# A change to a kernel

A Trainium2 kernel in raw Bass for eight cores. Each change is traced through the code before it is run; then its result is given, and at the end why.

## The reference

~~~python
import jax, jax.numpy as jnp
from jax import lax
D_MODEL = 2048
BATCH = 4
SEQ = 2048
DEPTH = 2
DEC_BATCH = 128
DEC_SEQ = 1
D_MIX_A = D_MODEL // 2
A_HEADS = 8
A_HEAD_DIM = D_MIX_A // A_HEADS
CHUNK = 128
D_MIX_B = D_MODEL // 2
POOL_WINDOWS = (2, 4, 8, 16)
POOL_GROUPS = 4
POOL_GROUP_DIM = D_MIX_B // POOL_GROUPS
POOL_BUF = 15
D_MIX_C = D_MODEL // 2
CONV_WIDTH = 31
CONV_BUF = CONV_WIDTH - 1
N_BRANCH = 3
N_IN = 2 * D_MIX_A + D_MIX_B + 2 * D_MIX_C + N_BRANCH * D_MODEL
D_FF = ((8 * D_MODEL // 3 + 255) // 256) * 256
LN_EPS = 1e-5
def layer_norm(x, g, b):
    xf = x.astype(jnp.float32)
    mu = jnp.mean(xf, axis=-1, keepdims=True)
    xc = xf - mu
    var = jnp.mean(xc * xc, axis=-1, keepdims=True)
    y = xc * lax.rsqrt(var + LN_EPS) * g.astype(jnp.float32) + b.astype(jnp.float32)
    return y.astype(x.dtype)
def chunk_spatial_mix(v, ws, bs):
    b, t, c = v.shape
    n_chunks = -(-t // CHUNK)
    pad = n_chunks * CHUNK - t
    vp = jnp.pad(v, ((0, 0), (0, pad), (0, 0))).reshape(b, n_chunks, CHUNK, A_HEADS, A_HEAD_DIM)
    causal = jnp.tril(jnp.ones((CHUNK, CHUNK), dtype=bool))
    wm = jnp.where(causal[None], ws, 0).astype(v.dtype)
    s = jnp.einsum('hij,bcjhd->bcihd', wm, vp) + jnp.transpose(bs)[None, None, :, :, None]
    return s.reshape(b, n_chunks * CHUNK, c)[:, :t]
def multiscale_pool(xb, prefix, w_group, scale):
    b, t, _ = xb.shape
    p_len = prefix.shape[1]
    ext = jnp.concatenate([prefix, xb], axis=1)
    extf = ext.astype(jnp.float32)
    cs = jnp.pad(jnp.cumsum(extf, axis=1), ((0, 0), (1, 0), (0, 0)))
    pos = jnp.arange(p_len, p_len + t)
    parts = []
    for g, w in enumerate(POOL_WINDOWS):
        lo = jnp.maximum(pos - w + 1, 0)
        cnt = (pos - lo + 1).astype(jnp.float32)
        sl = slice(g * POOL_GROUP_DIM, (g + 1) * POOL_GROUP_DIM)
        win = cs[:, pos + 1, sl] - cs[:, lo, sl]
        parts.append(win / cnt[None, :, None])
    pooled = (jnp.concatenate(parts, axis=-1) - extf[:, p_len:]).astype(xb.dtype)
    pg = pooled.reshape(b, t, POOL_GROUPS, POOL_GROUP_DIM)
    mixed = jnp.einsum('btgc,gcd->btgd', pg, w_group).reshape(b, t, D_MIX_B)
    return mixed * scale, ext[:, -POOL_BUF:]
def causal_depthwise_conv(c, prefix, w_dw, b_dw):
    ext = jnp.concatenate([prefix, c], axis=1)
    out = lax.conv_general_dilated(
        ext, w_dw[:, None, :].astype(ext.dtype), window_strides=(1,), padding='VALID',
        dimension_numbers=('NWC', 'WIO', 'NWC'), feature_group_count=D_MIX_C)
    return out + b_dw, ext[:, -CONV_BUF:]
def decoder_layer(x, pool_prefix, conv_prefix, alpha,
                  w_in, b_in, a_ln_g, a_ln_b, a_ws, a_bs, w_a_out,
                  b_w_group, b_scale, w_b_out,
                  c_w_dw, c_b_dw, c_ln_g, c_ln_b, w_c_out,
                  w_out, ln1_g, ln1_b, w_ffn_up, w_ffn_down, ln2_g, ln2_b):
    h = jnp.einsum('btd,dn->btn', x, w_in) + b_in
    s1 = 2 * D_MIX_A
    s2 = s1 + D_MIX_B
    s3 = s2 + 2 * D_MIX_C
    h_a, h_b, h_c, h_g = h[..., :s1], h[..., s1:s2], h[..., s2:s3], h[..., s3:]
    u, v = jnp.split(jax.nn.gelu(h_a, approximate=False), 2, axis=-1)
    v = layer_norm(v, a_ln_g, a_ln_b)
    y_a = jnp.einsum('btc,cd->btd', u * chunk_spatial_mix(v, a_ws, a_bs), w_a_out)
    pooled, pool_rows = multiscale_pool(h_b, pool_prefix, b_w_group, b_scale)
    y_b = jnp.einsum('btc,cd->btd', pooled, w_b_out)
    c_val, c_gate = jnp.split(h_c, 2, axis=-1)
    conv, conv_rows = causal_depthwise_conv(c_val * jax.nn.sigmoid(c_gate), conv_prefix, c_w_dw, c_b_dw)
    y_c = jnp.einsum('btc,cd->btd', jax.nn.silu(layer_norm(conv, c_ln_g, c_ln_b)), w_c_out)
    gates = jax.nn.sigmoid(h_g).reshape(h_g.shape[:-1] + (N_BRANCH, D_MODEL))
    merged = gates[..., 0, :] * y_a + gates[..., 1, :] * y_b + gates[..., 2, :] * y_c
    mix = jnp.einsum('btc,cd->btd', merged, w_out)
    x = layer_norm(alpha * x + mix, ln1_g, ln1_b)
    f_gate, f_up = jnp.split(jnp.einsum('btd,df->btf', x, w_ffn_up), 2, axis=-1)
    ffn = jnp.einsum('btf,fd->btd', jax.nn.silu(f_gate) * f_up, w_ffn_down)
    x = layer_norm(alpha * x + ffn, ln2_g, ln2_b)
    return x, pool_rows, conv_rows, v
def setup_inputs(seed: int = 0) -> dict:
    key = jax.random.key(seed)
    ks = jax.random.split(key, 26)
    beta = (8.0 * DEPTH) ** -0.25
    def nrm(k, shape, scale):
        return jax.random.normal(k, shape, jnp.float32) * scale
    def gain(k, shape):
        return 1.0 + nrm(k, shape, 0.02)
    L = DEPTH
    return {
        "x_prompt": nrm(ks[0], (BATCH, SEQ, D_MODEL), 1.0),
        "x_sample": nrm(ks[1], (DEC_BATCH, DEC_SEQ, D_MODEL), 1.0),
        "state_pool": nrm(ks[2], (L, DEC_BATCH, POOL_BUF, D_MIX_B), 1.0),
        "state_conv": nrm(ks[3], (L, DEC_BATCH, CONV_BUF, D_MIX_C), 1.0),
        "w_in": nrm(ks[4], (L, D_MODEL, N_IN), D_MODEL ** -0.5),
        "b_in": nrm(ks[5], (L, N_IN), 0.02),
        "a_ln_g": gain(ks[6], (L, D_MIX_A)),
        "a_ln_b": nrm(ks[7], (L, D_MIX_A), 0.02),
        "a_ws": nrm(ks[8], (L, A_HEADS, CHUNK, CHUNK), 0.5 * CHUNK ** -0.5),
        "a_bs": 1.0 + nrm(ks[9], (L, A_HEADS, CHUNK), 0.1),
        "w_a_out": nrm(ks[10], (L, D_MIX_A, D_MODEL), beta * D_MIX_A ** -0.5),
        "b_w_group": nrm(ks[11], (L, POOL_GROUPS, POOL_GROUP_DIM, POOL_GROUP_DIM), POOL_GROUP_DIM ** -0.5),
        "b_scale": 1.0 + nrm(ks[12], (L, D_MIX_B), 0.1),
        "w_b_out": nrm(ks[13], (L, D_MIX_B, D_MODEL), beta * D_MIX_B ** -0.5),
        "c_w_dw": nrm(ks[14], (L, CONV_WIDTH, D_MIX_C), CONV_WIDTH ** -0.5),
        "c_b_dw": nrm(ks[15], (L, D_MIX_C), 0.02),
        "c_ln_g": gain(ks[16], (L, D_MIX_C)),
        "c_ln_b": nrm(ks[17], (L, D_MIX_C), 0.02),
        "w_c_out": nrm(ks[18], (L, D_MIX_C, D_MODEL), beta * D_MIX_C ** -0.5),
        "w_out": nrm(ks[19], (L, D_MODEL, D_MODEL), beta * D_MODEL ** -0.5),
        "ln1_g": gain(ks[20], (L, D_MODEL)),
        "ln1_b": nrm(ks[21], (L, D_MODEL), 0.02),
        "w_ffn_up": nrm(ks[22], (L, D_MODEL, 2 * D_FF), D_MODEL ** -0.5),
        "w_ffn_down": nrm(ks[23], (L, D_FF, D_MODEL), beta * D_FF ** -0.5),
        "ln2_g": gain(ks[24], (L, D_MODEL)),
        "ln2_b": nrm(ks[25], (L, D_MODEL), 0.02),
    }
def reference(x_prompt, x_sample, state_pool, state_conv,
              w_in, b_in, a_ln_g, a_ln_b, a_ws, a_bs, w_a_out,
              b_w_group, b_scale, w_b_out,
              c_w_dw, c_b_dw, c_ln_g, c_ln_b, w_c_out,
              w_out, ln1_g, ln1_b, w_ffn_up, w_ffn_down, ln2_g, ln2_b):
    alpha = (2.0 * DEPTH) ** 0.25
    n_prompt = x_prompt.shape[0]
    yp = x_prompt
    ys = x_sample
    pool_p, conv_p, pool_s, conv_s, v_s = [], [], [], [], []
    for l in range(DEPTH):
        lw = (w_in[l], b_in[l], a_ln_g[l], a_ln_b[l], a_ws[l], a_bs[l], w_a_out[l],
              b_w_group[l], b_scale[l], w_b_out[l],
              c_w_dw[l], c_b_dw[l], c_ln_g[l], c_ln_b[l], w_c_out[l],
              w_out[l], ln1_g[l], ln1_b[l], w_ffn_up[l], w_ffn_down[l], ln2_g[l], ln2_b[l])
        pool0 = jnp.zeros((n_prompt, 0, D_MIX_B), yp.dtype)
        conv0 = jnp.zeros((n_prompt, CONV_BUF, D_MIX_C), yp.dtype)
        yp, pr, cr, _ = decoder_layer(yp, pool0, conv0, alpha, *lw)
        ys, ps, cs, vs = decoder_layer(ys, state_pool[l].astype(ys.dtype), state_conv[l].astype(ys.dtype), alpha, *lw)
        pool_p.append(pr)
        conv_p.append(cr)
        pool_s.append(ps)
        conv_s.append(cs)
        v_s.append(vs)
    new_pool_prompt = jnp.stack(pool_p, axis=0)
    new_conv_prompt = jnp.stack(conv_p, axis=0)
    new_pool_sample = jnp.stack(pool_s, axis=0)
    new_conv_sample = jnp.stack(conv_s, axis=0)
    new_chunk_v_sample = jnp.stack(v_s, axis=0)
    return (yp, ys, new_pool_prompt, new_conv_prompt, new_pool_sample, new_conv_sample, new_chunk_v_sample)
~~~

## The kernel

This version passes the check below. Parts that the changes do not touch are left out, as marked.

~~~python
import numpy as np
from contextlib import ExitStack
import concourse.bass as bass
import concourse.mybir as mybir
from concourse.bass_utils import run_bass_kernel_spmd
F32 = mybir.dt.float32
BF16 = mybir.dt.bfloat16
AF = mybir.ActivationFunctionType
ALU = mybir.AluOpType
AX = mybir.AxisListType
D = 2048
NIN = 11264
DFF = 5632
DEPTH = 2
# ... lines 15 to 26 left out
PV_WDW = 120
# ... lines 28 to 30 left out
        self.sem = stack.enter_context(nc.semaphore(name))
        self.name = name
        self.n = 0
        self.after = {}
        self.known = known
    def up(self, *key, by=1):
        self.n += by
        assert key not in self.after, (self.name, key)
        self.after[key] = self.n
        return by
    def at(self, *key):
        if self.known is None:
            return 1
        return self.known["sig", self.name][key]
# ... lines 45 to 48 left out
    def wait_ge(self, sig, value):
        if self.seen.get(sig.name, 0) < value:
            self.seen[sig.name] = value
            self.engine.wait_ge(sig.sem, value)
# ... lines 53 to 65 left out
        before = self.order[i - self.size] if i >= self.size else None
# ... lines 67 to 80 left out
        self.before = {}
# ... lines 82 to 139 left out
def packed_panels():
    keys = [key[1:] for key in panel_loads() if key[0] == 0 and key[1] not in ("sp", "sc", "ln")]
    return {key: n for n, key in enumerate(keys)}
PACKED = packed_panels()
def emit(nc, known):
    def din(name, shape):
        return nc.dram_tensor(name, list(shape), F32, kind="ExternalInput").ap()
    def dout(name, shape):
        return nc.dram_tensor(name, list(shape), F32, kind="ExternalOutput").ap()
    xin = din("xin", [NTOK, D])
    xinT = din("xinT", [D, NTOK])
    maskd = din("mask", [128, 1])
    invcd = din("invc", [128, 64])
    identd = din("ident", [128, 128])
    causd = din("causT", [128, 128])
    causHd = din("causH", [128, 30])
    seld = din("sel", [128, 4, 128])
    st_pool = din("st_pool", [DEPTH, 16, 15, 1024])
    st_conv = din("st_conv", [DEPTH, 16, 30, 1024])
    st_poolT = din("st_poolT", [DEPTH, 128, 8, 16, 15])
    st_convT = din("st_convT", [DEPTH, 128, 8, 16, 30])
    wpk = din("wpk", [DEPTH, len(PACKED), 128, 4096])
    b_wg = din("b_w_group", [DEPTH, 4, 256, 256])
    pvec = din("pvec", [DEPTH, 128, PV_N])
# ... lines 164 to 169 stand in the diff
    yp = dout("yp", [1024, D])
    ys = dout("ys", [16, D])
    o_pool_p = dout("o_pool_p", [DEPTH, 15, 1024])
    o_conv_p = dout("o_conv_p", [DEPTH, 30, 1024])
# ... lines 174 to 179 stand in the diff
            return st.enter_context(nc.sbuf_tensor(name, list(shape), dt))
        wsl = [sb(f"wsl{i}", [128, 4096], BF16) for i in range(5)]
        xT = sb("xT", [128, 16, NTOK], BF16)
        x = sb("x", [128, 9, D])
        big = sb("big", [128, 8560])
# ... lines 185 to 190 stand in the diff
        wmT = sb("wmT", [128, 8, 128], BF16)
        wmH = sb("wmH", [128, 8, 30], BF16)
        wdg = sb("wdg", [16, 8, 16], BF16)
        mask = sb("mask_s", [128, 1])
        epsT = sb("epsT", [128, 1])
        invc = sb("invc_s", [128, 64])
        stats = [sb(f"stats{i}", [128, 32]) for i in range(10)]
        gtail = sb("gtail", [128, 8, 46])
        hbtail = sb("hbtail", [128, 8, 31])
        poolS = sb("poolS", [128, 8, 16])
        convS = sb("convS", [128, 8, 16])
        gsig = [sb(f"gsig{i}", [128, 367]) for i in range(3)]
        sqb = [sb(f"sq{i}", [128, 357]) for i in range(2)]
        tmp = sb("tmp", [128, 1088])
        ps = [st.enter_context(nc.psum_tensor(f"ps{i}", [128, 512], F32)) for i in range(8)]
        psb = [p.bitcast(BF16) for p in ps]
        def part(base, off, shape, dt=F32):
            n = 1
            for s_ in shape[1:]:
                n *= s_
            if dt == F32:
                ap = base[:, off // 4:off // 4 + n]
            else:
                ap = base.bitcast(BF16)[:, off // 2:off // 2 + n]
            if len(shape) == 3:
                ap = ap.rearrange("p (a b) -> p a b", b=shape[2])
# ... lines 217 to 225 stand in the diff
        hbx = [part(xf_, A1 + i * 4276, [128, 1069]) for i in range(2)]
        ptA = part(xf_, A1 + 8552, [128, 1069])
        ptB = part(xf_, A1 + 12828, [128, 1069])
        cact = part(xf_, A1, [128, 8, 1070], BF16)
        awf = part(xf_, A2, [128, 8, 128])
        caus = part(xf_, A2 + 4096, [128, 128])
        awH = part(xf_, A2 + 4608, [128, 8, 30])
        causH = part(xf_, A2 + 5568, [128, 30])
        w00 = part(xf_, A2 + 5688, [128, 8])
        rst = part(xf_, A2 + 5720, [128, 512])
        rres = part(xf_, A2 + 7768, [128, 512])
        rmid = part(xf_, A2 + 9816, [128, 512], BF16)
        bmix = part(xf_, A2, [128, 8, 1070], BF16)
        vbf = part(xf_, A3, [128, 10, 1024], BF16)
        macc = part(xf_, A3, [128, 2, 1070])
        conv = part(big, 0, [128, 8, 1070])
        rowbuf = [part(big, i * 4096, [128, 1024]) for i in range(2)]
        merged = part(big, 0, [128, 16, 1070], BF16)
        hT = merged
        xb16 = part(tmp, 0, [128, 2048], BF16)
        WG = part(tmp, 0, [128, 8, 256], BF16)
        meanb = part(tmp, 0, [128, 357])
        rstdb = part(tmp, 1428, [128, 357])
# ... lines 249 to 252 left out
        def spread(ap, *dims):
            return bass.AP(ap.tensor, ap.offset, [list(ap.ap[0])] + [list(d) for d in dims])
        signals = {}
        def signal(name):
            s = Signal(nc, st, name, known)
            signals[name] = s
            return s
        cst = signal("cst_loaded")
# ... lines 261 to 266 left out
        xst = [signal(f"x{t}_stored") for t in range(9)]
# ... lines 268 to 271 left out
        full = signal("psum_full")
# ... lines 273 to 284 left out
        hb = signal("hbx_made")
        pl = signal("pooled_made")
        bm = signal("bmix_made")
# ... lines 288 to 294 stand in the diff
        var = signal("conv_var_made")
        cstd = signal("conv_std_made")
        cn = signal("conv_normalised")
# ... lines 298 to 319 left out
        def _(pe):
# ... lines 321 to 342 left out
            def transposes(l, at, t):
                R = rows_of(0 if at == "in" else l, t)
                W.wait_ge(consts, consts.at("identb"))
                W.wait_ge(xb, xb.at(l, at, t))
                for half in range(2):
                    b = open_bank("tr", l, at, t, half)
                    for kk in range(8):
                        k = half * 8 + kk
                        ins = pe.transpose(psb[b][:, kk * 128:kk * 128 + R], xb16[0:R, k * 128:(k + 1) * 128], identb[0:R, 0:R])
# ... lines 352 to 361 left out
            def b_block(l, ch, i):
                c0, n = BB[l][i]
                need_xT(l, "in", c0, n)
                need_panel(l, "b", ch // 2)
                matmuls(panel(16, 256, l, "b", ch // 2), 16, ch % 2 * 128, xT, c0, n, "hb", l, ch, i)
                if i == 2 and ch % 2:
# ... lines 368 to 379 stand in the diff
                W.wait_ge(pl, pl.at(l, 2 * g + 1))
                for dd in range(2):
                    for i, (c0, n) in enumerate(FB[l]):
                        matmuls(WG[:, 2 * g:2 * g + 2, :], 2, dd * 128, pooled, c0, n, "bm", l, 2 * g + dd, i)
            def branches_cb(l):
# ... lines 385 to 387 left out
                else:
# ... lines 389 to 398 left out
                    b_block(l, 0, 1)
                    transposes(l, "in", 8)
# ... lines 401 to 415 stand in the diff
                pool_mix(l, 3)
            def conv_stats(l, j):
# ... lines 418 to 420 left out
                for ch in range(8):
                    W.wait_ge(cv, cv.at(l, ch, 2))
                    W.wait_ge(cvs, cvs.at(l, ch))
                    ins = pe.matmul(ps[b][:, 0:n], lhsT=ones32[:, :], rhs=conv[:, ch, c0:c0 + n], start=ch == 0, stop=ch == 7)
                ins.then_inc(full.sem, full.up("sum", l, j))
                b = open_bank("sumsq", l, j)
                for ch in range(8):
                    W.wait_ge(sqs, sqs.at(l, j, ch))
                    ins = pe.matmul(ps[b][:, 0:n], lhsT=ones32[:, :], rhs=squares[ch % 5][:, 0:n], start=ch == 0, stop=ch == 7)
                    ins.then_inc(full.sem, full.up("sumsq", l, j, ch))
            def v_tile(l, at, c0, R):
                for hh in range(2):
                    b = open_bank("v", l, at, hh)
                    pe.matmul(ps[b][0:R, 0:512], lhsT=sel[:, hh, 0:R], rhs=row[:, 0:512], start=True, stop=False)
                    for k in range(16):
                        need_panel(l, "v", hh, k // 8)
                        ins = pe.matmul(ps[b][0:R, 0:512], lhsT=xT[:, k, c0:c0 + R],
# ... lines 438 to 483 left out
            def branch_a(l):
# ... lines 485 to 504 left out
                W.wait_ge(glx, glx.at(l, 7))
# ... lines 506 to 511 left out
            def merge(l):
                for dp in range(8):
                    for bi in BRANCHES:
                        src = (uT, bmix, cact)[bi]
# ... lines 516 to 529 left out
            def out_tile(l, db, t):
                R = rows_of(l, t)
# ... lines 532 to 540 left out
            def down_tile(l, j, db, t):
                R = rows_of(l, t)
# ... lines 543 to 596 left out
            W.wait_ge(cst, cst.at("all"))
# ... lines 598 to 604 left out
        def _(act):
            W = Waiter(act)
            def cast_x(l, at, t):
                order = (at, t) == ("mid", 0) or (at, t) == ("in", 0)
                R = rows_of(0 if at == "in" else l, t)
# ... lines 610 to 617 left out
            def evict_xT(l, at, t):
                R = rows_of(0 if at == "in" else l, t)
                for half in range(2):
                    W.wait_ge(full, full.at("tr", l, at, t, half))
                    src = psb[banks.of("tr", l, at, t, half)][:, 0:1024].rearrange("p (k c) -> p k c", c=128)[:, :, 0:R]
                    act.copy(out=xT[:, half * 8:half * 8 + 8, t * 128:t * 128 + R],
                             in_=src).then_inc(xTs.sem, xTs.up(l, at, t, half))
                    banks.give(xTs, "tr", l, at, t, half)
            def std(l, at, t):
                R = rows_of(l, t) if at != "v" else 16 if t == 8 else 128
# ... lines 628 to 644 left out
            def hb_evict(l, ch, i):
# ... lines 646 to 651 left out
                elif l:
                    for t in (2, 3):
                        W.wait_ge(xst[t], xst[t].at(0))
# ... lines 655 to 670 left out
            def conv_evict(l, ch):
                bias = PV(l, PV_CBD + ch)
                for i, (q0, n) in enumerate(QB[l]):
                    W.wait_ge(full, full.at("cv", l, ch, i))
                    b = ps[banks.of("cv", l, ch, i)]
                    m = 30 if q0 == 0 else 0
                    if m:
                        act.activation(out=conv[:, ch, COL_H:COL_E], in_=b[:, 0:30], func=AF.Identity, bias=bias, scale=1.0)
                    act.activation(out=conv[:, ch, q0 + m - 30:q0 + n - 30], in_=b[:, m:n], func=AF.Identity, bias=bias,
                                   scale=1.0).then_inc(cv.sem, cv.up(l, ch, i))
                    banks.give(cv, "cv", l, ch, i)
            def pool_mix_evict(l, g):
                W.wait_ge(mixw, mixw.at(l))
                if l:
                    for t in (4, 5, 6):
                        W.wait_ge(xst[t], xst[t].at(0))
# ... lines 687 to 693 left out
            def branches_cb(l):
# ... lines 695 to 697 left out
                else:
# ... lines 699 to 714 left out
                    cast_x(l, "in", 8)
                    hb_evict(l, 0, 1)
                    evict_xT(l, "in", 8)
# ... lines 718 to 732 stand in the diff
                pool_mix_evict(l, 3)
            def gelu_v(l, n, at, R):
                for hh in range(2):
# ... lines 736 to 741 left out
                    act.activation(out=vraw[n % 2][0:R, hh * 512:hh * 512 + 512], in_=ps[banks.of("v", l, at, hh)][0:R, 0:512],
                                   func=AF.Gelu).then_inc(vr.sem, vr.up(l, at, hh))
                    banks.give(vr, "v", l, at, hh)
            def conv_squares(l, j):
                c0, n = FB[l][j]
                W.wait_ge(gx, gx.at("cval", l, 7, 2))
                for ch in range(8):
                    W.wait_ge(cvs, cvs.at(l, ch))
                    W.wait_ge(cv, cv.at(l, ch, 2))
                    if ch >= 5:
                        W.wait_ge(full, full.at("sumsq", l, j, ch - 5))
                    elif j:
                        W.wait_ge(full, full.at("sumsq", l, j - 1, 7))
                    elif l:
# ... lines 756 to 778 left out
            def copy_rows(l, n, i, kind):
                W.wait_ge(ca, ca.at(l, 2, 7))
                for half in range(2):
                    W.wait_ge(full, full.at("rows", l, kind, half))
                    act.copy(out=rowbuf[i][0:n, half * 512:half * 512 + 512],
                             in_=ps[banks.of("rows", l, kind, half)][0:n, 0:512]).then_inc(tev.sem, tev.up(l, kind, half))
# ... lines 785 to 858 left out
            W.wait_ge(cst, cst.at("all"))
# ... lines 860 to 866 left out
        def _(dve):
            W = Waiter(dve)
            def stepped(ins):
                ins.then_inc(step.sem, step.up(step.n))
                W.wait_ge(step, step.n)
# ... lines 872 to 884 left out
            def ln_row(l, at, t):
                R = rows_of(l, t)
# ... lines 887 to 896 left out
            def evict_x(l, at, t, db, first, sig, *key):
                R = rows_of(l, t)
# ... lines 899 to 901 left out
                if first:
                    ins = dve.scalar_tensor_tensor(out=xs, in0=xs, scalar=ALPHA, in1=p, op0=ALU.mult, op1=ALU.add)
                else:
                    ins = dve.tensor_tensor(out=xs, in0=xs, in1=p, op=ALU.add)
                ins.then_inc(sig.sem, sig.up(*key))
                banks.give(sig, *key)
            def x_stats(l, at, t, dbs, sig):
                R = rows_of(l, t)
# ... lines 910 to 926 left out
            def states(l):
                W.wait_ge(*slot_loads[l, "sp"])
                st3 = slotf[slots.of(l, "sp")][:, 0:1920].rearrange("p (c b k) -> p c b k", c=8, k=15)
                if l:
                    for t in (3, 4):
                        W.wait_ge(xst[t], xst[t].at(0))
                for g, w in enumerate(POOL_W):
                    for ch in (2 * g, 2 * g + 1):
                        if w > 2:
                            ins = dve.reduce_sum(out=poolS[:, ch, :], in_=st3[:, ch, :, 16 - w:15], axis=AX.X)
                        else:
                            ins = dve.tensor_copy(out=poolS[:, ch, :], in_=st3[:, ch, :, 14])
                stepped(ins)
                slots.give(step, l, "sp")
                for half in range(2):
                    W.wait_ge(*slot_loads[l, "sc", half])
                    st4 = slotf[slots.of(l, "sc", half)][:, 0:1920].rearrange("p (c b k) -> p c b k", c=4, k=30)
                    for c4 in range(4):
                        ch = half * 4 + c4
                        wcol = PV_WDW + ch * 31
                        w3 = spread(pv[:, l, wcol:wcol + 30], [0, 16], [1, 30])
                        t3 = (ptA, ptB)[ch % 2][:, 0:480].rearrange("p (b k) -> p b k", k=30)
                        stepped(dve.tensor_tensor(out=t3, in0=st4[:, c4, :, :], in1=w3, op=ALU.mult))
                        if c4 == 3:
                            slots.give(step, l, "sc", half)
                        stepped(dve.reduce_sum(out=convS[:, ch, :], in_=t3, axis=AX.X))
# ... lines 953 to 955 left out
            def glu_block(l, ch, i):
                c0, n = BB[l][i]
                g = gsig[(gs.at("cg", l, ch, i) - 1) % 3]
                G = glu[ch % 2]
                bias = PV(l, PV_BIN + 24 + ch)
# ... lines 961 to 967 stand in the diff
                if i == 2:
                    if l:
# ... lines 970 to 981 left out
                if i == 2:
                    lo = 0 if l == 0 else 30
                    W.wait_ge(gx, gx.n)
                    dve.tensor_scalar(out=G[:, lo:60], in0=G[:, lo:60], scalar1=mask[:, 0:1], scalar2=None,
                                      op0=ALU.mult).then_inc(glx.sem, glx.up(l, ch))
            def conv_sample(l, ch):
                W.wait_ge(sts, sts.at(l))
# ... lines 989 to 1002 stand in the diff
                w = POOL_W[g]
                lo = 0 if l == 0 else 30
# ... lines 1005 to 1007 left out
                elif l:
                    for t in (1, 2, 4):
                        W.wait_ge(xst[t], xst[t].at(0))
                stepped(dve.tensor_scalar(out=B[:, lo:45], in0=B[:, lo:45], scalar1=mask[:, 0:1], scalar2=None, op0=ALU.mult))
                cur = B
                off = lo
                for sh, dst in [(1, ptA), (2, ptB), (4, ptA), (8, ptB)][:g + 1]:
                    no = off + sh
                    stepped(dve.tensor_tensor(out=dst[:, no:1069], in0=cur[:, no:1069], in1=cur[:, off:1069 - sh], op=ALU.add))
                    cur = dst
                    off = no
                P = pooled[:, ch % 2, :]
# ... lines 1020 to 1024 left out
                stepped(dve.tensor_tensor(out=cur[:, 45:61], in0=cur[:, 45:61], in1=invc[:, g * 16:g * 16 + 16], op=ALU.mult))
# ... lines 1026 to 1028 left out
                stepped(dve.tensor_tensor(out=poolS[:, ch, :], in0=poolS[:, ch, :], in1=hnew, op=ALU.add))
                dve.scalar_tensor_tensor(out=P[:, COL_S:COL_H], in0=poolS[:, ch, :], scalar=1.0 / w, in1=hnew, op0=ALU.mult,
                                         op1=ALU.subtract).then_inc(pl.sem, pl.up(l, ch))
# ... lines 1032 to 1042 stand in the diff
                    ln_row(0, "ln2", 6)
                    ln_row(0, "ln2", 7)
# ... lines 1045 to 1051 stand in the diff
                mix_weights(l)
# ... lines 1053 to 1064 stand in the diff
                for hh in range(2):
                    W.wait_ge(vr, vr.at(l, at, hh))
                    ins = ln_stats(l, "v", at, R, [(hh, vraw[n % 2][0:R, hh * 512:hh * 512 + 512])])
                stepped(ins)
                ln_mean(l, "v", at, R, 2)
            def v_norm(l, n, at, R):
                src = vraw[n % 2][0:R, :]
                W.wait_ge(vgl, vgl.at(l))
                ln_scale(l, "v", at, R, src, vgb[0:R, 0, :])
                ins = dve.scalar_tensor_tensor(out=src if at == 8 else vbf[0:R, at, :], in0=src, scalar=stats[at][0:R, 26:27],
                                               in1=vgb[0:R, 1, :], op0=ALU.mult, op1=ALU.add)
                ins.then_inc(lnd.sem, lnd.up(l, "v", at))
                if at == 8:
                    W.wait_ge(lnd, lnd.n)
                    dve.tensor_copy(out=vbf[0:R, 8, :], in_=src).then_inc(vb.sem, vb.up(l, 8))
            def conv_mean(l, j):
                n = FB[l][j][1]
                W.wait_ge(full, full.at("sum", l, j))
                stepped(dve.tensor_scalar(out=meanb[:, 0:n], in0=ps[banks.of("sum", l, j)][:, 0:n], scalar1=1.0 / 1024,
                                          scalar2=None, op0=ALU.mult))
                banks.give(step, "sum", l, j)
                stepped(dve.tensor_tensor(out=rstdb[:, 0:n], in0=meanb[:, 0:n], in1=meanb[:, 0:n], op=ALU.mult))
                W.wait_ge(full, full.at("sumsq", l, j, 7))
                dve.scalar_tensor_tensor(out=rstdb[:, 0:n], in0=ps[banks.of("sumsq", l, j)][:, 0:n], scalar=1.0 / 1024,
                                         in1=rstdb[:, 0:n], op0=ALU.mult, op1=ALU.subtract).then_inc(var.sem, var.up(l, j))
                banks.give(var, "sumsq", l, j)
            def conv_norm(l, j):
                c0, n = FB[l][j]
                for ch in range(8):
                    c = conv[:, ch, c0:c0 + n]
                    ins = dve.tensor_tensor(out=c, in0=c, in1=meanb[:, 0:n], op=ALU.subtract)
# ... lines 1096 to 1111 left out
            def mix_tail(l):
                for kind, c0, n in (("mix_s", COL_S, 16), ("mix_h", COL_H, 30))[:2 - l]:
                    for hh in range(2):
                        W.wait_ge(full, full.at(kind, l, hh))
                        dst = uT[:, hh * 4:hh * 4 + 4, c0:c0 + n]
                        src = ps[banks.of(kind, l, hh)][:, 0:4 * n].rearrange("p (h c) -> p h c", c=n)
                        dve.tensor_tensor(out=dst, in0=src, in1=dst, op=ALU.mult).then_inc(mx.sem, mx.up(l, kind, hh))
                        banks.give(mx, kind, l, hh)
            def branch_a(l):
                vt = v_tiles(l)
                if l:
                    for t in (6, 7, 8):
                        W.wait_ge(xst[t], xst[t].at(0))
# ... lines 1125 to 1206 left out
            W.wait_ge(cst, cst.at("all"))
            dve.tensor_copy(out=identb[:], in_=ident[:]).then_inc(consts.sem, consts.up("identb"))
# ... lines 1209 to 1224 left out
        def _(pool):
# ... lines 1226 to 1244 left out
            def xT_piece(i):
                c0, n = (BB[0] + ((COL_F, 68),))[i]
                src = xinT.rearrange("(k p) n -> p k n", p=128)[:, :, c0:c0 + n]
                pool.dma_start(out=xT[:, :, c0:c0 + n], in_=src).then_inc(xTl[i].sem, xTl[i].up("all", by=16))
            for key in panel_loads():
# ... lines 1250 to 1259 left out
                if key == (0, "b", 0):
                    xT_piece(3)
                    pool.dma_start(out=sel[:, :, :], in_=seld).then_inc(sell.sem, sell.up("all", by=16))
                if key[1:] == ("c", 2):
                    if key[0]:
                        W.wait_ge(full, full.at("tr", 1, "in", 8, 1))
                    for g in range(4):
                        pool.dma_start(out=WG[:, 2 * g:2 * g + 2, :], in_=b_wg[key[0], g].rearrange("(c p) d -> p c d", p=128)
                                       ).then_inc(wgl.sem, wgl.up(key[0], g, by=16))
        @block.sync
        def _(sp):
            W = Waiter(sp)
            def mix_consts(l):
                if l:
                    W.wait_ge(xb, xb.at(l, "in", 5))
                    for t in (4, 5):
                        W.wait_ge(xst[t], xst[t].at(0))
                sp.dma_start(out=awf, in_=awsT[l].rearrange("p (h i) -> p h i", i=128)).then_inc(lc.sem, lc.up(l, 0, by=16))
                sp.dma_start(out=caus, in_=causd).then_inc(lc.sem, lc.up(l, 1, by=16))
                sp.dma_start(out=awH, in_=awsHd[l].rearrange("p (h i) -> p h i", i=30)).then_inc(lc.sem, lc.up(l, 2, by=16))
                sp.dma_start(out=causH, in_=causHd).then_inc(lc.sem, lc.up(l, 3, by=16))
                sp.dma_start(out=w00, in_=aw00[l].partition_broadcast(128)).then_inc(lc.sem, lc.up(l, 4, by=16))
                sp.dma_start(out=rst, in_=rowst[l]).then_inc(lc.sem, lc.up(l, 5, by=16))
            def store_rows(l):
                for half in range(2):
                    cols = slice(half * 512, half * 512 + 512)
                    W.wait_ge(tev, tev.at(l, "c", half))
                    sp.dma_start(out=o_conv_p[l][:, cols], in_=rowbuf[0][0:30, cols]).then_inc(rows.sem, rows.up(l, "cp", half, by=16))
                    sp.dma_start(out=o_conv_s[l][:, 29, cols], in_=rowbuf[0][30:46, cols]
                                 ).then_inc(rows.sem, rows.up(l, "cn", half, by=16))
                for half in range(2):
                    cols = slice(half * 512, half * 512 + 512)
                    W.wait_ge(tev, tev.at(l, "b", half))
# ... lines 1293 to 1306 stand in the diff
                sp.dma_start(out=o_v_s[l], in_=vraw[0][0:16, :]).then_inc(vstored.sem, vstored.up(l, by=16))
                store_rows(l)
                W.wait_ge(gx, gx.at("br", l, 7, 0, 1, 2))
                for t in range(9):
                    R = rows_of(l, t)
                    src = xkeep if l else xin
                    if l:
                        W.wait_ge(xst[t], xst[t].at(0))
                    sp.dma_start(out=x[0:R, t, :], in_=src[t * 128:t * 128 + R, :]).then_inc(xld[t].sem, xld[t].up(l, by=16))
                for t in range(9):
                    R = rows_of(l, t)
                    W.wait_ge(lnd, lnd.at(l, "ln2", t))
                    dst = xkeep[t * 128:t * 128 + R, :] if l == 0 else ys if t == 8 else yp[t * 128:t * 128 + 128, :]
                    sp.dma_start(out=dst, in_=x[0:R, t, :]).then_inc(xst[t].sem, xst[t].up(l, by=16))
            for t in range(9):
                W.wait_ge(xst[t], xst[t].at(1))
# ... lines 1323 to 1329 left out
def build_program():
    known = None
    for _ in range(2):
        nc = bass.Bass("TRN2", target_bir_lowering=False)
# ... lines 1334 to 1336 left out
def _prep_inputs(inp):
    f = lambda a: np.ascontiguousarray(np.asarray(a, dtype=np.float32))
    xp = f(inp["x_prompt"])
    xs = f(inp["x_sample"])
    sp = f(inp["state_pool"])
    sc = f(inp["state_conv"])
    b_in = f(inp["b_in"])
    L = DEPTH
    pvec = np.zeros((L, 128, PV_N), np.float32)
    fm = lambda v: v.reshape(L, -1, 128).transpose(0, 2, 1)
    pvec[:, :, PV_BIN:PV_BIN + 88] = fm(b_in)
    pvec[:, :, PV_BSC:PV_BSC + 8] = fm(f(inp["b_scale"]))
    pvec[:, :, PV_CBD:PV_CBD + 8] = fm(f(inp["c_b_dw"]))
    pvec[:, :, PV_CLG:PV_CLG + 8] = fm(f(inp["c_ln_g"]))
# ... lines 1351 to 1356 stand in the diff
    awsT = np.ascontiguousarray(a_ws.transpose(0, 3, 1, 2)).reshape(L, 128, 1024)
    halo = np.concatenate([np.arange(98, 128), np.arange(68, 98), np.arange(0, 68)])
    awsH = np.ascontiguousarray(awsT.reshape(L, 128, 8, 128)[:, halo, :, 98:128]).reshape(L, 128, 240)
    a_bs = f(inp["a_bs"]).reshape(L, 1024)
    aw00 = np.ascontiguousarray(a_ws[:, :, 0, 0]).reshape(L, 8)
    rowst = np.zeros((L, 128, 512), np.float32)
    sel = np.zeros((128, 4, 128), np.float32)
    for part in (0, 32, 64):
        rowst[:, part:part + 2] = b_in[:, 1024:2048].reshape(L, 2, 512)
        rowst[:, part + 2:part + 4] = a_bs.reshape(L, 2, 512)
        for j in range(4):
            sel[part + j, j] = 1.0
    ident = np.eye(128, dtype=np.float32)
    causT = np.triu(np.ones((128, 128), np.float32))
    causH = np.ascontiguousarray(causT[halo, 98:128])
# ... lines 1372 to 1378 stand in the diff
    w_out = f(inp["w_out"])
    w_down = f(inp["w_ffn_down"])
    w_br = [f(inp[k]) for k in ("w_a_out", "w_b_out", "w_c_out")]
    def lay(w, r0, nr, c0, nc):
        return w[r0:r0 + nr, c0:c0 + nc].reshape(nr // 128, 128, nc).transpose(1, 0, 2)
    wpk = np.zeros((L, len(PACKED), 128, 4096), np.float32)
    for l in range(L):
        for key, i in PACKED.items():
# ... lines 1387 to 1389 left out
            elif kind == "f":
                p = [lay(w_up[l], 0, D, at[0] * 128, 128), lay(w_up[l], 0, D, DFF + at[0] * 128, 128)]
            elif kind == "b":
                p = [lay(w_in[l], 0, D, 2048 + at[0] * 256, 256)]
            elif kind == "v":
                p = [lay(w_in[l], at[1] * 1024, 1024, 1024 + at[0] * 512, 512)]
            elif kind == "u":
                p = [lay(w_in[l], 0, D, at[0] * 256, 256)]
            elif kind == "gate":
                p = [lay(w_in[l], 0, D, 5120 + at[1] * 2048 + at[0] * 256, 256)]
            elif kind == "br":
                p = [lay(w_br[at[1]][l], 0, 1024, at[0] * 256, 256)]
            elif kind == "out":
# ... lines 1403 to 1432 left out
def kernel(**inputs):
# ... lines 1434 to 1438 left out
    R = res.results
# ... lines 1440 to 1458 left out
~~~

## The check

Each version is built for the chip and then run in the instruction-level simulator with its race detector on. The run must end, and the outputs must be finite and agree with the reference within bounds. A version can fail by a data race, a semaphore race, a deadlock, NaN or inf, wrong values, a read of memory that it has not written, or a refusal by the build. The simulator fills memory that was never written with NaN and refuses most reads of bytes that still belong to an earlier tile.

## Change 1, to the kernel above

~~~diff
--- before.py
+++ after.py
@@ -164,6 +164,8 @@
     rowv = din("rowv", [DEPTH, 2, 1024])
     lnv = din("lnv", [DEPTH, 4, D])
     awsT = din("awsT", [DEPTH, 128, 8 * 128])
+    ident4d = din("ident4", [128, 32])
+    wdw4d = din("wdw4", [DEPTH, 128, 256])
     awsHd = din("awsH", [DEPTH, 128, 8 * 30])
     rowst = din("rowst", [DEPTH, 128, 512])
     aw00 = din("a_w00", [DEPTH, 8])
@@ -174,6 +176,7 @@
     o_pool_s = dout("o_pool_s", [DEPTH, 16, 15, 1024])
     o_conv_s = dout("o_conv_s", [DEPTH, 16, 30, 1024])
     o_v_s = dout("o_v_s", [DEPTH, 16, 1024])
+    gkeep = [nc.dram_tensor(f"gkeep{i}", [128, 1088], BF16, kind="Internal").ap() for i in range(2)]
     xkeep = nc.dram_tensor("xkeep", [WIDTH[0], D], F32, kind="Internal").ap()
     with ExitStack() as st:
         def sb(name, shape, dt=F32):
@@ -185,6 +188,7 @@
         pv = sb("pv", [128, DEPTH, PV_N])
         ident = sb("ident_s", [128, 128])
         identb = sb("identb", [128, 128], BF16)
+        ident4 = sb("ident4_s", [128, 32])
         ones32 = sb("ones32", [128, 128])
         sel = sb("sel_s", [128, 4, 128], BF16)
         row = sb("row", [128, 512], BF16)
@@ -217,9 +221,11 @@
             return ap
         xf_ = x[:, :, :].rearrange("p a b -> p (a b)")
         A1, A2, A3 = 17120, 34240, 51360
-        glu = [part(xf_, i * 2168, [128, 1084], BF16) for i in range(2)]
-        dgb = part(xf_, 4336, [128, 31, 128], BF16)
-        pooled = part(xf_, 12272, [128, 2, 1070], BF16)
+        glu = [part(xf_, i * 2176, [128, 1088], BF16) for i in range(2)]
+        tapw = [part(xf_, 4352 + i * 2048, [128, 32, 32], BF16) for i in range(2)]
+        pooled = part(xf_, 8448, [128, 2, 1070], BF16)
+        wdw4 = part(xf_, 12728, [128, 256])
+        shifted = [part(xf_, A3 + i * 8656, [128, 4, 1082], BF16) for i in range(2)]
         vraw = [part(xf_, i * 4096, [128, 1024]) for i in range(2)]
         vgb = part(xf_, 8192, [128, 2, 1024])
         uT = part(xf_, 0, [128, 8, 1070], BF16)
@@ -288,7 +294,10 @@
         gs = signal("gsig_made")
         gx = signal("gsig_used")
         glx = signal("glu_made")
-        dg = signal("diag_made")
+        dg = signal("taps_made")
+        wdl = signal("taps_loaded")
+        gst = [signal(f"glu{i}_stored") for i in range(2)]
+        shl = [signal(f"glu{i}_shifted") for i in range(2)]
         cv = signal("conv_made")
         cvs = signal("conv_sample_made")
         sqs = signal("square_made")
@@ -368,12 +377,14 @@
                     slots.give(full, l, "b", ch // 2)
             def conv_pe(l, ch):
                 W.wait_ge(dg, dg.at(l, ch))
-                W.wait_ge(glx, glx.at(l, ch))
+                W.wait_ge(shl[ch % 2], shl[ch % 2].at(l, ch, 3))
                 for i, (q0, n) in enumerate(QB[l]):
                     b = open_bank("cv", l, ch, i)
-                    for k in range(31):
-                        ins = pe.matmul(ps[b][:, 0:n], lhsT=dgb[:, k, :], rhs=glu[ch % 2][:, q0 + k:q0 + k + n],
-                                        start=k == 0, stop=k == 30)
+                    for m in range(8):
+                        for g in range(4):
+                            ins = pe.matmul(ps[b][32 * g:32 * g + 32, 0:n], lhsT=tapw[ch % 2][:, g * 8 + m, :],
+                                            rhs=shifted[ch % 2][:, g, q0 + 4 * m:q0 + 4 * m + n],
+                                            start=m == 0, stop=m == 7, tile_position=(0, 32 * g))
                     ins.then_inc(full.sem, full.up("cv", l, ch, i))
             def pool_mix(l, g):
                 W.wait_ge(wgl, wgl.at(l, 3))
@@ -401,15 +412,15 @@
                     c_block(l, 0, 2)
                     c_block(l, 1, 2)
                     b_block(l, 0, 2)
-                conv_pe(l, 0)
                 for ch in range(2, 8):
                     for i in range(3):
                         c_block(l, ch, i)
                     if ch % 2:
                         pool_mix(l, ch // 2 - 1)
-                    conv_pe(l, ch - 1)
+                    conv_pe(l, ch - 2)
                     for i in range(3):
                         b_block(l, ch - 1, i)
+                conv_pe(l, 6)
                 for i in range(3):
                     b_block(l, 7, i)
                 conv_pe(l, 7)
@@ -718,15 +729,15 @@
                     c_gate(l, 0, 2)
                     c_gate(l, 1, 2)
                     hb_evict(l, 0, 2)
-                conv_evict(l, 0)
                 for ch in range(2, 8):
                     for i in range(3):
                         c_gate(l, ch, i)
                     if ch % 2:
                         pool_mix_evict(l, ch // 2 - 1)
-                    conv_evict(l, ch - 1)
+                    conv_evict(l, ch - 2)
                     for i in range(3):
                         hb_evict(l, ch - 1, i)
+                conv_evict(l, 6)
                 for i in range(3):
                     hb_evict(l, 7, i)
                 conv_evict(l, 7)
@@ -961,7 +972,7 @@
                 W.wait_ge(gs, gs.at("cg", l, ch, i))
                 W.wait_ge(full, full.at("cval", l, ch, i))
                 if ch >= 2:
-                    W.wait_ge(full, full.at("cv", l, ch - 2, 2))
+                    W.wait_ge(gst[ch % 2], gst[ch % 2].at(l, ch - 2))
                 elif l:
                     W.wait_ge(xst[0], xst[0].at(0))
                 p = ps[banks.of("cval", l, ch, i)]
@@ -989,14 +1000,19 @@
                 W.wait_ge(glx, glx.at(l, ch))
                 dve.scalar_tensor_tensor(out=conv[:, ch, COL_S:COL_H], in0=gtail[:, ch, 30:46], scalar=PV(l, PV_WDW + ch * 31 + 30),
                                          in1=convS[:, ch, :], op0=ALU.mult, op1=ALU.add).then_inc(cvs.sem, cvs.up(l, ch))
-            def diag(l, ch):
-                if ch:
-                    W.wait_ge(full, full.at("cv", l, ch - 1, 2))
-                elif l:
-                    W.wait_ge(xst[1], xst[1].at(0))
-                wb = pv[:, l, PV_WDW + ch * 31:PV_WDW + ch * 31 + 31]
-                dve.tensor_tensor(out=dgb, in0=spread(identb[:, :], [0, 31], [1, 128]), in1=spread(wb, [1, 31], [0, 128]),
+            def taps(l, ch):
+                W.wait_ge(wdl, wdl.at(l))
+                if ch >= 2:
+                    W.wait_ge(full, full.at("cv", l, ch - 2, 2))
+                dve.tensor_tensor(out=tapw[ch % 2], in0=spread(ident4[:, :], [0, 32], [1, 32]),
+                                  in1=spread(wdw4[:, ch * 32:ch * 32 + 32], [1, 32], [0, 32]),
                                   op=ALU.mult).then_inc(dg.sem, dg.up(l, ch))
+            def pad_glu(l):
+                if l:
+                    W.wait_ge(xst[0], xst[0].at(0))
+                for i in range(2):
+                    ins = dve.memset(glu[i][:, 1084:1088], 0.0)
+                stepped(ins)
             def pool_windows(l, ch):
                 B = hbx[ch % 2]
                 g = ch // 2
@@ -1032,11 +1048,12 @@
                 W.wait_ge(pl, pl.n)
             def branches_cb(l):
                 if l == 0:
-                    diag(l, 0)
+                    pad_glu(l)
                     for what, ch, i in START_C:
                         if what == "c":
                             glu_block(l, ch, i)
                 else:
+                    pad_glu(l)
                     glu_block(l, 0, 0)
                     ln_row(0, "ln2", 5)
                     glu_block(l, 1, 0)
@@ -1045,7 +1062,6 @@
                     glu_block(l, 0, 1)
                     ln_row(0, "ln2", 8)
                     glu_block(l, 1, 1)
-                    diag(l, 0)
                     glu_block(l, 0, 2)
                     glu_block(l, 1, 2)
                 states(l)
@@ -1053,12 +1069,13 @@
                 conv_sample(l, 0)
                 conv_sample(l, 1)
                 for ch in range(2, 8):
-                    diag(l, ch - 1)
+                    taps(l, ch - 2)
                     pool_windows(l, ch - 2)
                     for i in range(3):
                         glu_block(l, ch, i)
                     conv_sample(l, ch)
-                diag(l, 7)
+                taps(l, 6)
+                taps(l, 7)
                 pool_windows(l, 6)
                 pool_windows(l, 7)
             def v_stats(l, n, at, R):
@@ -1293,14 +1310,36 @@
                     sp.dma_start(out=o_pool_p[l][:, cols], in_=rowbuf[1][0:15, cols]).then_inc(rows.sem, rows.up(l, "pp", half, by=16))
                     sp.dma_start(out=o_pool_s[l][:, 14, cols], in_=rowbuf[1][15:31, cols]
                                  ).then_inc(rows.sem, rows.up(l, "all" if half else "pn", by=16))
+            def shift_glu(l, ch):
+                i = ch % 2
+                W.wait_ge(glx, glx.at(l, ch))
+                if ch >= 2:
+                    W.wait_ge(shl[i], shl[i].at(l, ch - 2, 3))
+                    W.wait_ge(full, full.at("cv", l, ch - 2, 2))
+                elif l:
+                    W.wait_ge(shl[i], shl[i].n)
+                    for t in (6, 7, 8):
+                        W.wait_ge(xst[t], xst[t].at(0))
+                lo = 30 * l
+                sp.dma_start(out=gkeep[i][:, lo:1088], in_=glu[i][:, lo:1088]).then_inc(gst[i].sem, gst[i].up(l, ch, by=16))
+                W.wait_ge(gst[i], gst[i].at(l, ch))
+                for s in range(4):
+                    src = bass.AP(gkeep[i].tensor, gkeep[i].offset + s, [[1088, 32], [32 * 1088, 4], [1, 1082]])
+                    sp.dma_start(out=shifted[i][32 * s:32 * s + 32, :, :], in_=src).then_inc(shl[i].sem, shl[i].up(l, ch, s, by=16))
+            sp.dma_start(out=ident4[:], in_=ident4d).then_inc(cst.sem, cst.up("id4", by=16))
             sp.dma_start(out=pv[:], in_=pvec.rearrange("l p n -> p l n")).then_inc(cst.sem, cst.up(0, by=16))
             sp.dma_start(out=ident[:], in_=identd).then_inc(cst.sem, cst.up(1, by=16))
             sp.dma_start(out=mask[:], in_=maskd).then_inc(cst.sem, cst.up(2, by=16))
             sp.dma_start(out=invc[:], in_=invcd).then_inc(cst.sem, cst.up("all", by=16))
             for l in range(DEPTH):
+                if l:
+                    W.wait_ge(xst[1], xst[1].at(0))
+                sp.dma_start(out=wdw4, in_=wdw4d[l]).then_inc(wdl.sem, wdl.up(l, by=16))
                 mix_consts(l)
                 sp.dma_start(out=o_pool_s[l][:, 0:14, :], in_=st_pool[l][:, 1:15, :]).then_inc(moved.sem, moved.up("pool", l, by=16))
                 sp.dma_start(out=o_conv_s[l][:, 0:29, :], in_=st_conv[l][:, 1:30, :]).then_inc(moved.sem, moved.up("conv", l, by=16))
+                for ch in range(8):
+                    shift_glu(l, ch)
                 W.wait_ge(full, full.at("bm", l, 7, 2))
                 sp.dma_start(out=vgb, in_=rowv[l].partition_broadcast(128)).then_inc(vgl.sem, vgl.up(l, by=16))
                 W.wait_ge(lnd, lnd.at(l, "v", 8))
@@ -1351,6 +1390,8 @@
     pvec[:, :, PV_CLB:PV_CLB + 8] = fm(f(inp["c_ln_b"]))
     wdw = f(inp["c_w_dw"])
     pvec[:, :, PV_WDW:PV_WDW + 248] = wdw.reshape(L, 31, 8, 128).transpose(0, 3, 2, 1).reshape(L, 128, 248)
+    w32 = np.concatenate([wdw, np.zeros((L, 1, 1024), np.float32)], axis=1)
+    wdw4 = w32.reshape(L, 8, 4, 8, 4, 32).transpose(0, 2, 5, 3, 4, 1).reshape(L, 128, 256)
     rowv = np.stack([f(inp["a_ln_g"]), f(inp["a_ln_b"])], axis=1)
     lnv = np.stack([f(inp["ln1_g"]), f(inp["ln1_b"]), f(inp["ln2_g"]), f(inp["ln2_b"])], axis=1)
     a_ws = f(inp["a_ws"])
@@ -1372,7 +1413,7 @@
     shared = {
         "ident": ident, "causT": causT, "causH": causH, "sel": sel, "rowst": rowst, "awsH": awsH,
         "b_w_group": f(inp["b_w_group"]), "pvec": pvec, "rowv": np.ascontiguousarray(rowv), "lnv": np.ascontiguousarray(lnv),
-        "awsT": awsT, "a_w00": aw00,
+        "awsT": awsT, "a_w00": aw00, "wdw4": np.ascontiguousarray(wdw4), "ident4": np.tile(np.eye(32, dtype=np.float32), (4, 1)),
     }
     w_in = f(inp["w_in"])
     w_up = f(inp["w_ffn_up"])
~~~

### Trace

1. The diff, hunk by hunk.
- Inputs: `ident4` [128,32] and `wdw4` [2,128,256].
- DRAM: `gkeep[0..1]` [128,1088] BF16.
- SBUF: `ident4_s`, 128 bytes per partition.
- Views in `x`: `glu` widens to 1088, `dgb` becomes two `tapw`, `pooled` moves to 8448, `wdw4` sits at 12728, and two `shifted` start at A3.
- Signals: `wdl`, `gst[2]`, `shl[2]`.
- PE: `conv_pe` makes 32 column-tiled matmuls per block instead of 31 full ones.
- PE and ACT: the convolution runs one channel block later.
- DVE: `glu_block` waits on `gst`; `diag` gives way to `taps` and `pad_glu`.
- SP: `shift_glu`, the `ident4` load and the `wdw4` load.
- Host: both layouts.

2. The arithmetic. `w32` splits its axes as (m, s, ch, g, c); the transpose gives partition 32s+c and column ch*32+g*8+m. `taps` puts that weight on the diagonal of `tapw[:, g*8+m, :]`. `shifted` holds channel 32g+c at column n+s. The matmul then sums tap 4m+s times glu column q0+4m+s+n, for taps 0 to 31, with tap 31 zero. The maths agrees.

3. Extents. The removed loop reached glu column 1083 with k=30, so q0+n is at most 1054. The new read ends at 1054+28 = 1082, the width of `shifted`. With s=3 the last source column is 1084, inside 1088; `dve.memset(glu[i][:, 1084:1088], 0.0)` fills it. In layer 1 the store starts at column 30; `gkeep` columns 0 to 29 keep layer 0 values, which were written. No unwritten byte enters.

4. Bytes in `x`, where a tile is 8192 bytes.
- `glu` takes 0 to 4352, `tapw` 4352 to 8448, `pooled` 8448 to 12728, `wdw4` 12728 to 13752, below A1 = 17120.
- `shifted` takes 51360 to 68672 of 73728, in tiles 6, 7 and 8.
- The views do not overlap one another in this phase. `vbf` shares A3.

5. PSUM. Each column tile g writes partitions 32g to 32g+31 of one bank, and each has its own start. The Trainium skill's PSUM page scopes the clear to bank × quadrant, so the four groups do not erase one another. `tile_position=(0, 32 * g)` matches lhsT starting at partition 0 and output at 32g, as the TensorE page requires. The skill also states that matmuls complete in program order, so one increment on the last is enough.

6. Could the DMA counts be met early? `shl[i]` rises by 16 four times per block, and PE waits for key (l, ch, 3), the sum of all four. The next four are issued only after `full.at("cv", l, ch - 2, 2)`. `gst[i]` has one store in flight. The `gkeep` overwrite follows the `shl` wait. The new `cst.up("id4")` is included in the cumulative "all". These counts are sound.

7. Reuse in the loop. `glu_block(ch)` waits `gst.at(l, ch - 2)`, so the store has read glu. `taps(ch)` waits cv(ch-2). `pool_mix(l, 3)` stands after `conv_pe(l, 7)`, so SP's wait on bm(7,2) puts the `vgb` load after the reads of `tapw` and `pooled`. The `wdw4` reads precede dg(7), on which PE conv 7 waited. `vraw` and `vbf` depend on v matmuls, which the printed functions place under the later branch A.

8. Can it lock up? First trip, ch=2: DVE makes taps(0); SP needs only glx(0); PE conv 0 then runs. Middle, ch=5: DVE taps(3) waits cv(1), issued by PE in trip 3 using taps(1) from DVE trip 3. glu_block(5) waits gst(3), which SP issues after cv(1). Last: taps(7) waits cv(5), from PE trip 7. ACT evicts in the same order as PE. In layer 1, SP's layer 0 stores wait for `ln_row(0, "ln2", 8)`, which DVE reaches after block-0 and block-1 glu work needing no layer 1 SP load. No cycle appears.

9. Layer 1 reuse of x by SP. Each x tile has two readers after ln2: the store on SP and `cast_x(1, "in", t)` on ACT. Does the `wdw4` load, waiting only on xst[1], race with the cast of tile 1? SP has already waited lnd(0,"ln2",8), which DVE issues after `glu_block(1,0,0)` and `glu_block(l, 0, 1)`. Those need cval, hence xT from the transposes, hence the early casts. That closes. `shifted` follows glx(1,0), whose block 2 follows `transposes(l, "in", 8)`, and xst 6, 7, 8; that closes too. `tapw` follows `wdl`, which carries xst[1].

10. The same question for `pad_glu` in layer 1. It is now the first line of the else branch, before `glu_block(l, 0, 0)`. Its only wait is `W.wait_ge(xst[0], xst[0].at(0))`. It writes bytes 2168 to 2176 and 4344 to 4352, all in x tile 0. The store of tile 0 is covered. The ACT read of tile 0 by `cast_x(1, "in", 0)` is not: xst[0] is raised by SP's DMA, which waits only for lnd, so it says nothing of that cast.
The former first write there, in `glu_block`, waited for cval(1,0,0), and that chain (cval, xT, transposes, xb) contains the cast. The memset precedes that wait. `mix_consts` waits `xb.at(l, "in", 5)` besides xst for the same kind of reuse; `pad_glu` names no xb.

11. Could something earlier on DVE order it? DVE has done ln_row for the tiles before 5, which need ACT's std. If ACT's cast of tile 0 were placed before the std of tile 4 or earlier, ACT's FIFO order would carry the cast. The ACT lines for the end of layer 0 and lines 699 to 714 are left out, as are PE lines 389 to 398, so that chain cannot be shown or excluded. The transposes visible for "in" stand in the layer 1 branch, after layer 0's work, which gives DVE no PE-side order before `pad_glu`. In layer 0 the memset has no such predecessor.

12. Remaining operands. `ident4` and `wdw4` are fp32 SBUF inputs starting at partition 0, with BF16 output, legal on DVE. The SP DMAs keep their dtype. Each DRAM source run is 1082 contiguous elements and each SBUF destination takes partitions from dim 0.

13. Weighing. The arithmetic, counts, banks and extents hold, and no deadlock is seen. One fault has no printed line closing it: the layer 1 memset of glu's pad can overwrite tile 0 while ACT still casts it, since xst[0] covers only the store. The forecast is a data race on x tile 0, with the reservation that an unseen ACT order might cover it.

Verdict before the run: it fails with a data race (chance of passing: 42 in 100).

### Result

The version passed the check. It also gave the right result on a Trainium2 chip.

## Why change 1 passed

A near version produced NaN or inf:

~~~text
NonfiniteError: x has 7 nan elements, 0.005026424632352941%
~~~

From that version to this one:

~~~diff
--- before.py
+++ after.py
@@ -1321,5 +1321,6 @@
                     for t in (6, 7, 8):
                         W.wait_ge(xst[t], xst[t].at(0))
-                sp.dma_start(out=gkeep[i], in_=glu[i]).then_inc(gst[i].sem, gst[i].up(l, ch, by=16))
+                lo = 30 * l
+                sp.dma_start(out=gkeep[i][:, lo:1088], in_=glu[i][:, lo:1088]).then_inc(gst[i].sem, gst[i].up(l, ch, by=16))
                 W.wait_ge(gst[i], gst[i].at(l, ch))
                 for s in range(4):
~~~

The likeliest place to break is the store of `glu` in layer 1. `glu[0]` and `glu[1]` are views of `x` tile 0. There, layer 0 left fp32 rows, and the printed layer 1 code masks only from `lo = 0 if l == 0 else 30`, in `G[:, lo:60]`. Columns 0 to 29 therefore still hold fp32 bytes read as BF16. The low half of an fp32 word can have an all-ones exponent.

The near version stored all of `glu[i]`. Its message, 7 NaN at 0.005026424632352941%, gives 139264 elements, which is 128 × 1088: the DMA's source operand, in the memory named `x`. The 30 columns hold 3840 BF16 halves, 1920 of them low halves; at about one in 256, some 7 are expected. The message does not name the layer, but the repair does: `lo` is 0 in layer 0, so only the layer 1 store changed.

`lo = 30 * l` keeps those columns out of the store. `gkeep` columns 0 to 29 then keep what layer 0 stored, finite and written, so the shifted loads read no NaN. The rule comes from the code and the message: every element a DMA moves must hold a finite value of the dtype it is read as.

The trace in hindsight. Step 13 and one claim of step 11 went wrong. Step 10 is right that `W.wait_ge(xst[0], xst[0].at(0))` covers only the store. Step 13 turned a missing printed wait into a forecast of a race. Step 11 had named the order that could close it: DVE reaches `pad_glu` after the earlier ln2 rows, which need ACT's results, and ACT's queue is strict FIFO. The race detector reported nothing on the passing version; which line supplies the order is not printed. Step 11's claim that no PE-side order exists was also unsupported.

Step 3 did visit the deciding line and noted that the store starts at column 30, but judged it only by whether bytes were written. `glu` over `x` tile 0, with `lo` at 30 in layer 1, would have shown that those columns are written fp32 data, which a store of the whole view would read as BF16. The suspected race on tile 0 was not a fault that the check found: the passing version contains the memset and ran clean.

To carry over. When a DMA copies a whole view that shares bytes with a buffer of another dtype, check which columns this pass has rewritten: stale fp32 words read as BF16 can be NaN although every byte was written.
